# Expert loop of the MoE stage: per-engine round loop regrouped into an outer loop of four-trip groups with an inner loop

A Trainium2 kernel in raw Bass, reviewed for correctness before it was run.

## The reference

~~~python
import math
import jax, jax.numpy as jnp
from jax import lax
import numpy as np
D_MODEL = 1024
BATCH = 1
SEQ = 1024
DEPTH = 1
D_MIX = D_MODEL
D_ATTN = D_MIX // 2
D_POOL = D_MIX - D_ATTN
N_DIFF_HEADS = 4
DIFF_QK_DIM = D_ATTN // (2 * N_DIFF_HEADS)
DIFF_V_DIM = 2 * DIFF_QK_DIM
POOL_WINDOWS = (2, 4, 8, 16)
N_POOL_GROUPS = len(POOL_WINDOWS)
POOL_GROUP_DIM = D_POOL // N_POOL_GROUPS
D_IN_PROJ = 3 * D_ATTN + D_POOL
N_EXPERTS = 32
TOP_K = 4
D_FF = D_MODEL
SWIGLU_LIMIT = 7.0
SWIGLU_ALPHA = 1.702
Q_BLOCK = 128
MOE_BLOCK = 128
RMS_EPS = 1e-5
kernel_name = "hymba_style_diffattn_pool_moe_block"
def rmsnorm(x, g):
    xf = x.astype(jnp.float32)
    y = xf * lax.rsqrt(jnp.mean(xf * xf, axis=-1, keepdims=True) + RMS_EPS)
    return (y * g.astype(jnp.float32)).astype(x.dtype)
def diff_attention(q, k, v, lam, subln_g, lambda_init):
    B, S, H, _, DK = q.shape
    nb = S // Q_BLOCK
    qb = jnp.moveaxis(q.reshape(B, nb, Q_BLOCK, H, 2, DK), 1, 0)
    key_pos = jnp.arange(S)
    scale = DK ** -0.5
    def one_block(args):
        i, q_i = args
        q_pos = i * Q_BLOCK + jnp.arange(Q_BLOCK)
        s = jnp.einsum('bqhmd,bkhmd->bhmqk', q_i, k,
                       preferred_element_type=jnp.float32) * scale
        causal = key_pos[None, :] <= q_pos[:, None]
        s = jnp.where(causal, s, -jnp.inf)
        p = jax.nn.softmax(s, axis=-1)
        a = p[:, :, 0] - lam * p[:, :, 1]
        return jnp.einsum('bhqk,bkhd->bqhd', a.astype(v.dtype), v)
    o = lax.map(one_block, (jnp.arange(nb), qb))
    o = jnp.moveaxis(o, 0, 1).reshape(B, S, H, DIFF_V_DIM)
    o = rmsnorm(o, subln_g) * (1.0 - lambda_init)
    return o.reshape(B, S, H * DIFF_V_DIM)
def multiscale_pool(u, w_pool, b_pool, pool_scale):
    B, S, _ = u.shape
    uf = u.astype(jnp.float32).reshape(B, S, N_POOL_GROUPS, POOL_GROUP_DIM)
    csum = jnp.cumsum(uf, axis=1)
    pos1 = jnp.arange(1, S + 1)
    outs = []
    for g, w in enumerate(POOL_WINDOWS):
        c = csum[:, :, g]
        c_prev = jnp.pad(c, ((0, 0), (w, 0), (0, 0)))[:, :S]
        cnt = jnp.minimum(pos1, w).astype(jnp.float32)[None, :, None]
        outs.append((c - c_prev) / cnt - uf[:, :, g])
    z = jnp.stack(outs, axis=2).astype(u.dtype)
    y = jnp.einsum('bsgc,gcd->bsgd', z, w_pool) + b_pool
    return y.reshape(B, S, D_POOL) * pool_scale
def moe(h, router_w, router_b, w_gate, b_gate, w_up, b_up, w_down, b_down):
    T = h.shape[0]
    logits = (h @ router_w + router_b).astype(jnp.float32)
    top_vals, top_idx = lax.top_k(logits, TOP_K)
    gates = jax.nn.softmax(top_vals, axis=-1)
    A = T * TOP_K
    flat_e = top_idx.reshape(A)
    flat_tok = jnp.arange(A, dtype=jnp.int32) // TOP_K
    flat_g = gates.reshape(A)
    order = jnp.argsort(flat_e)
    sorted_e = flat_e[order]
    counts = jnp.bincount(flat_e, length=N_EXPERTS)
    padded = ((counts + MOE_BLOCK - 1) // MOE_BLOCK) * MOE_BLOCK
    group_start = jnp.cumsum(counts) - counts
    padded_end = jnp.cumsum(padded)
    padded_start = padded_end - padded
    dest = padded_start[sorted_e] + (jnp.arange(A) - group_start[sorted_e])
    n_blocks = (A + N_EXPERTS * (MOE_BLOCK - 1) + MOE_BLOCK - 1) // MOE_BLOCK
    P = n_blocks * MOE_BLOCK
    slot_tok = jnp.zeros((P,), jnp.int32).at[dest].set(flat_tok[order])
    slot_gate = jnp.zeros((P,), jnp.float32).at[dest].set(flat_g[order])
    block_expert = jnp.clip(
        jnp.searchsorted(padded_end, jnp.arange(n_blocks) * MOE_BLOCK, side='right'),
        0, N_EXPERTS - 1)
    def expert_block(args):
        e, tok, g = args
        xb = h[tok]
        gate = jnp.minimum(xb @ w_gate[e] + b_gate[e], SWIGLU_LIMIT)
        up = jnp.clip(xb @ w_up[e] + b_up[e], -SWIGLU_LIMIT, SWIGLU_LIMIT)
        act = gate * jax.nn.sigmoid(SWIGLU_ALPHA * gate) * (up + 1.0)
        y = act @ w_down[e] + b_down[e]
        return y * g.astype(y.dtype)[:, None]
    ys = lax.map(expert_block, (block_expert,
                                slot_tok.reshape(n_blocks, MOE_BLOCK),
                                slot_gate.reshape(n_blocks, MOE_BLOCK)))
    return jnp.zeros_like(h).at[slot_tok].add(ys.reshape(P, h.shape[1]))
def setup_inputs(seed: int = 0) -> dict:
    key = jax.random.key(seed)
    ks = jax.random.split(key, 24)
    f32 = jnp.float32
    L = DEPTH
    def nrm(k, shape, scale):
        return jax.random.normal(k, shape, f32) * scale
    return {
        "x": nrm(ks[0], (BATCH, SEQ, D_MODEL), 1.0),
        "norm1_g": 1.0 + nrm(ks[1], (L, D_MODEL), 0.02),
        "w_in": nrm(ks[2], (L, D_MODEL, D_IN_PROJ), D_MODEL ** -0.5),
        "lambda_q1": nrm(ks[3], (L, DIFF_QK_DIM), 0.1),
        "lambda_k1": nrm(ks[4], (L, DIFF_QK_DIM), 0.1),
        "lambda_q2": nrm(ks[5], (L, DIFF_QK_DIM), 0.1),
        "lambda_k2": nrm(ks[6], (L, DIFF_QK_DIM), 0.1),
        "subln_g": 1.0 + nrm(ks[7], (L, DIFF_V_DIM), 0.02),
        "w_pool": nrm(ks[8], (L, N_POOL_GROUPS, POOL_GROUP_DIM, POOL_GROUP_DIM), POOL_GROUP_DIM ** -0.5),
        "b_pool": nrm(ks[9], (L, N_POOL_GROUPS, POOL_GROUP_DIM), 0.01),
        "pool_scale": 1.0 + nrm(ks[10], (L, D_POOL), 0.02),
        "w_out": nrm(ks[11], (L, D_MIX, D_MODEL), D_MIX ** -0.5),
        "norm2_g": 1.0 + nrm(ks[12], (L, D_MODEL), 0.02),
        "router_w": nrm(ks[13], (L, D_MODEL, N_EXPERTS), D_MODEL ** -0.5),
        "router_b": nrm(ks[14], (L, N_EXPERTS), 0.01),
        "w_gate": nrm(ks[15], (L, N_EXPERTS, D_MODEL, D_FF), D_MODEL ** -0.5),
        "b_gate": nrm(ks[16], (L, N_EXPERTS, D_FF), 0.01),
        "w_up": nrm(ks[17], (L, N_EXPERTS, D_MODEL, D_FF), D_MODEL ** -0.5),
        "b_up": nrm(ks[18], (L, N_EXPERTS, D_FF), 0.01),
        "w_down": nrm(ks[19], (L, N_EXPERTS, D_FF, D_MODEL), D_FF ** -0.5),
        "b_down": nrm(ks[20], (L, N_EXPERTS, D_MODEL), 0.01),
        "final_g": 1.0 + nrm(ks[21], (D_MODEL,), 0.02),
    }
def reference(x, norm1_g, w_in, lambda_q1, lambda_k1, lambda_q2, lambda_k2, subln_g,
              w_pool, b_pool, pool_scale, w_out, norm2_g, router_w, router_b,
              w_gate, b_gate, w_up, b_up, w_down, b_down, final_g):
    B, S, D = x.shape
    for l in range(DEPTH):
        lambda_init = 0.8 - 0.6 * math.exp(-0.3 * l)
        lam = (jnp.exp(jnp.sum(lambda_q1[l].astype(jnp.float32) * lambda_k1[l].astype(jnp.float32)))
               - jnp.exp(jnp.sum(lambda_q2[l].astype(jnp.float32) * lambda_k2[l].astype(jnp.float32)))
               + lambda_init)
        h = rmsnorm(x, norm1_g[l])
        proj = h @ w_in[l]
        q, k, v, u = jnp.split(proj, [D_ATTN, 2 * D_ATTN, 3 * D_ATTN], axis=-1)
        q = q.reshape(B, S, N_DIFF_HEADS, 2, DIFF_QK_DIM)
        k = k.reshape(B, S, N_DIFF_HEADS, 2, DIFF_QK_DIM)
        v = v.reshape(B, S, N_DIFF_HEADS, DIFF_V_DIM)
        attn_out = diff_attention(q, k, v, lam, subln_g[l], lambda_init)
        pool_out = multiscale_pool(u, w_pool[l], b_pool[l], pool_scale[l])
        x = x + jnp.concatenate([attn_out, pool_out], axis=-1) @ w_out[l]
        h = rmsnorm(x, norm2_g[l])
        y = moe(h.reshape(B * S, D), router_w[l], router_b[l], w_gate[l], b_gate[l],
                w_up[l], b_up[l], w_down[l], b_down[l])
        x = x + y.reshape(B, S, D)
    return rmsnorm(x, final_g)
_drawn_inputs = setup_inputs
def setup_inputs(seed=0):
    import zlib
    import numpy as np
    out = dict(_drawn_inputs(seed))
    spreads = {}
    factors = {'lambda_q2': 34.365,
     'b_gate': 8.0,
     'b_up': 22.425,
     'b_down': 8.0,
     'final_g': 7.554,
     'b_pool': 2.893}
    for name, (base, spread) in spreads.items():
        noise = np.random.default_rng([zlib.crc32(name.encode()), seed]).standard_normal(out[name].shape)
        drawn = base * np.exp(spread * noise) if base else spread * noise
        out[name] = __import__('jax').numpy.asarray(drawn.astype(out[name].dtype))
    for name, factor in factors.items():
        out[name] = (out[name] * factor).astype(out[name].dtype)
    return out
~~~

## The kernel before

This version passed the check below.

Parts that the change does not touch are left out, as marked.

~~~python
import numpy as np
import concourse.bass as bass
import concourse.mybir as mybir
from concourse.alu_op_type import AluOpType as ALU
from contextlib import ExitStack
ACT = mybir.ActivationFunctionType
AX = mybir.AxisListType.X
F32, F32R, BF16, I32, U32 = mybir.dt.float32, mybir.dt.float32r, mybir.dt.bfloat16, mybir.dt.int32, mybir.dt.uint32
P = 128
S, D = 1024, 1024
TB, KC = S // P, D // P
D_ATTN, HEADS, DQK, DV = 512, 4, 64, 128
POOLS = 4
WMAX = 2 ** POOLS
LAMBDA_INIT = 0.8 - 0.6
EPS = 1e-5
E, TOPK = 32, 4
LIMIT, ALPHA = 7.0, 1.702
HALF = 512
SLOTS = 256
ITEMS = (S * TOPK + E * (SLOTS - 1)) // SLOTS
LEVELS = (96, 112, 120, 128, 136, 144, 152, 160, 176, 192, 224, 256)
ONE_HALF = sum(n <= P for n in LEVELS)
PAD = SLOTS
ROWS = S + PAD
GROUPS = 6
MASKED = -1e30
MAGIC = 0x5F3759DF
class Order:
    def __init__(self, eng, sem, base=0):
        self.eng, self.sem, self.n, self.base = eng, sem, 0, base
    def did(self, ins):
        self.n += 1
        ins.then_inc(self.sem, 1)
    def need(self):
        if isinstance(self.base, int) and not self.base + self.n:
            return
        self.eng.wait_ge(self.sem, self.base + self.n)
def bcast(ap, n):
    return ap.unsqueeze(2).broadcast_to([ap.shape[0], ap.shape[1], n])
def repeat(ap, n):
    return ap.unsqueeze(1).broadcast_to([ap.shape[0], n, ap.shape[1]])
def rsqrt_mean(eng, order, out, sums, tmp, n, extra=1.0):
    v, t, y = tmp[:, 0], tmp[:, 1], tmp[:, 2]
    order.need()
    order.did(eng.tensor_scalar(v, sums, 1.0 / n, EPS, ALU.mult, ALU.add))
    order.need()
    order.did(eng.tensor_scalar(y.bitcast(I32), v.bitcast(I32), -0.5, float(MAGIC), ALU.mult, ALU.add))
    for step in range(3):
        order.need()
        order.did(eng.tensor_tensor(t, y, y, ALU.mult))
        order.need()
        order.did(eng.tensor_tensor(t, t, v, ALU.mult))
        order.need()
        order.did(eng.tensor_scalar(t, t, -0.5, 1.5, ALU.mult, ALU.add))
        order.need()
        order.did(eng.tensor_tensor(y, y, t, ALU.mult))
    order.need()
    order.did(eng.tensor_scalar(out, y, float(extra), None, ALU.mult))
def mixer(nc, d, keep, rows):
    with ExitStack() as ctx:
        sb = lambda name, shape, dt=F32: ctx.enter_context(nc.sbuf_tensor(name, shape, dt))
        sem = lambda name: ctx.enter_context(nc.semaphore(name))
        ps = ctx.enter_context(nc.psum_tensor("ps_mixer", [P, 8, HALF], F32))
        x = sb("x", [P, TB, D])
        xn = sb("xn", [P, TB, D])
        hT = sb("hT", [P, KC, S])
        qkT = sb("qkT", [P, 2, HEADS, S])
        v = sb("v", [P, TB, D_ATTN])
        uT = sb("uT", [P, POOLS, S])
        ring = sb("w_ring", [P, 2, KC, HALF])
        g2 = sb("g2", [P, D])
        mask = sb("mask", [P, P])
        wp = sb("wp", [P, POOLS, P])
        rw = sb("rw", [P, KC, E])
        rb = sb("rb", [P, E])
        vec_rows = sb("vec_rows", [17, P])
        vec = sb("vec", [P, 17])
        lam_in = sb("lam_in", [P, 4, DQK])
        lam = sb("lam", [P, 8])
        ss = sb("ss", [P, TB])
        rstd = sb("rstd", [P, TB])
        tmp = sb("tmp", [P, 3, TB])
        inv_i = sb("inv_i", [P, WMAX], I32)
        inv = sb("inv", [P, 5, WMAX])
        o_rms = sb("o_rms", [P, 5, HEADS])
        soft = sb("soft", [P, 8, 2])
        r0 = sb("r0", [P, 2, HEADS])
        ident = keep.ident
        junk = uT[:, 3]
        pool_a, pool_b = xn[:, 0], xn[:, 1]
        probs = xn[:, 2:6]
        comb = xn[:, 6:8]
        combT = [a.rearrange("p (k t) -> p k t", t=P) for a in (xn[:, 1], uT[:, 0])]
        ot = xn[:, 0, HALF:D]
        o4 = ot.rearrange("p (h t) -> p h t", h=HEADS)
        o_sq = xn[:, 0, 0:HALF].rearrange("p (h t) -> p h t", h=HEADS)
        mixT, h2T = hT, qkT.rearrange("p a h s -> p (a h) s")
        g_in = vec[:, 0:8]
        b_pool, s_pool, g_sub = vec[:, 8:12], vec[:, 12:16], vec[:, 16:17]
        x_in = [sem(f"x_in{b}") for b in range(TB)]
        vec_in, lam_ld, g2_in, wp_in, rw_in, rb_in = (sem(n) for n in ("vec_in", "lam_ld", "g2_in", "wp_in", "rw_in", "rb_in"))
        w_in = [sem(f"w_in{i}") for i in range(6)]
        zeroed, zero_st = sem("zeroed"), [sem(f"zero_st{i}") for i in range(4)]
        consts, squares, normed, vec_ready = sem("consts"), sem("squares"), sem("normed"), sem("vec_ready")
        vec_mm, job_done, lam_exp = sem("vec_mm"), sem("job_done"), sem("lam_exp")
        ev = {"act": sem("ev_act"), "dve": sem("ev_dve")}
        order_s, pool_s, lam_s = sem("order_s"), sem("pool_s"), sem("lam_s")
        pooled = sem("pooled")
        scored, biased, exped, combined = sem("scored"), sem("biased"), sem("exped"), sem("combined")
        turned, turn_ev, o_done, o_out, o_norm, oT_done, mixed = (sem(n) for n in ("turned", "turn_ev", "o_done", "o_out", "o_norm", "oT_done", "mixed"))
        x1_ready, h2_ready, sq2 = (sem(n) for n in ("x1_ready", "h2_ready", "sq2"))
        st = [sem(f"st{i}") for i in range(2 * TB)]
        jobs = [("norm", q, k, "act" if k % 2 else "dve") for q in range(2) for k in range(KC)]
        jobs += [(w, h, q, "act" if q else "dve") for w in ("q", "k", "u") for h in range(4) for q in range(2)]
        jobs += [("v", b, 0, "act") for b in range(TB)]
        jobs += [("pool", g, q, "dve") for g in range(POOLS) for q in range(2)]
        first_out = len(jobs)
        outs = [("out", b, n, "dve") for b in range(TB) for n in range(2)]
        norm2 = [[("norm2", q, k, "act" if k % 2 else "dve") for k in range(KC)] for q in range(2)]
        router = [("router", q, 0, "dve") for q in range(2)]
        jobs += outs[:12] + norm2[0] + outs[12:] + router[:1] + norm2[1] + router[1:]
        tile_of = {"q": 0, "k": 1, "u": 2, "v": 3}
        def emptied(n):
            who = jobs[n][3]
            return who, sum(j[3] == who for j in jobs[:n + 1])
        units = [(i, h) for i in range(TB) for h in range(HEADS)]
        turns = [sum(-(-(i + 1) // 4) for i, h in units[:u]) for u in range(len(units) + 1)]
        with nc.Block() as block:
            @block.sync
            def _(sp):
                sp.dma_start(vec_rows[0:8, :], d["norm1_g"].rearrange("a (k p) -> (a k) p", p=P)).then_inc(vec_in, 16)
                sp.dma_start(vec_rows[8:12, :], d["b_pool"].rearrange("a g p -> (a g) p")).then_inc(vec_in, 16)
                sp.dma_start(vec_rows[12:16, :], d["pool_scale"].rearrange("a (g p) -> (a g) p", p=P)).then_inc(vec_in, 16)
                sp.dma_start(vec_rows[16:17, :], d["subln_g"]).then_inc(vec_in, 16)
                for b in range(TB):
                    sp.dma_start(x[:, b, :], d["x"][0, b * P:(b + 1) * P, :]).then_inc(x_in[b], 16)
                for t, c in enumerate((0, 1, 3, 2)):
                    if t >= 2:
                        sp.wait_ge(job_done, 16 + 8 * (t - 1))
                    sp.dma_start(ring[:, t % 2], d["w_in"][0, :, c * HALF:(c + 1) * HALF].rearrange(
                        "(k p) n -> p k n", p=P)).then_inc(w_in[t], 16)
                for n in range(2):
                    sp.wait_ge(job_done, 16 + 8 * (n + 3))
                    sp.dma_start(ring[:, n], d["w_out"][0, :, n * HALF:(n + 1) * HALF].rearrange(
                        "(k p) n -> p k n", p=P)).then_inc(w_in[4 + n], 16)
                for b in range(TB):
                    sp.wait_ge(x1_ready, 2 * (b + 1))
                    sp.dma_start(rows.x1[b * P:(b + 1) * P, :], x[:, b, :]).then_inc(st[b], 16)
                for b in range(TB):
                    sp.wait_ge(h2_ready, b + 1)
                    sp.dma_start(rows.h2[b * P:(b + 1) * P, :], xn[:, b, :]).then_inc(st[TB + b], 16)
                for s in st:
                    sp.wait_ge(s, 16)
            @block.gpsimd
            def _(pool):
                pool.memset(ident[:, :], 0.0).then_inc(consts, 1)
                pool.memset(mask[:, :], 0.0).then_inc(consts, 1)
                pool.iota(inv_i[:, :], [[1, WMAX]], base=1, channel_multiplier=0).then_inc(consts, 1)
# ... lines 160 to 170 left out
                for z in zero_st:
                    pool.wait_ge(z, 16)
                pool.sem_inc(zeroed, 1)
                o = Order(pool, pool_s)
                for i in range(TB):
# ... lines 176 to 266 left out
            def _(dve):
# ... lines 268 to 281 left out
                for g in range(POOLS):
                    o.did(dve.tensor_scalar(inv[:, g, :], inv[:, 4, :], 1.0 / 2 ** (g + 1), None, ALU.max))
                for first, end in ((0, 2), (2, 4), (4, 8)):
                    dve.wait_ge(squares, end)
                    c = slice(first, end)
                    rsqrt_mean(dve, o, rstd[:, c], ss[:, c], tmp[:, :, c], D)
                    o.need()
                    for b in range(first, end):
                        dve.tensor_scalar(xn[:, b, :], x[:, b, :], rstd[:, b:b + 1], None, ALU.mult).then_inc(normed, 1)
                dve.wait_ge(lam_exp, 1)
# ... lines 292 to 408 left out
            def _(pe):
# ... lines 410 to 504 left out
                for n in range(first_out, len(jobs)):
# ... lines 506 to 513 left out
                    elif what == "router":
                        last = max(m for m in range(n) if jobs[m][:2] == ("norm2", a))
                        pe.wait_ge(ev["dve"], emptied_no_out(last - 1)[1])
                        pe.wait_ge(ev["act"], emptied_no_out(last)[1])
                        pe.wait_ge(rw_in, 16)
                        for t in range(4):
# ... lines 520 to 527 left out
def routing(nc, d, keep, rows, r):
    with ExitStack() as ctx:
        sb = lambda name, shape, dt=F32: ctx.enter_context(nc.sbuf_tensor(name, shape, dt))
        sem = lambda name: ctx.enter_context(nc.semaphore(name))
        ps = ctx.enter_context(nc.psum_tensor("ps_routing", [P, 4, HALF], F32))
# ... lines 533 to 549 left out
        meta_st, meta_ld = sem("meta_st"), sem("meta_ld")
        with nc.Block() as block:
            @block.gpsimd
            def _(pool):
# ... lines 554 to 597 left out
            def _(dve):
# ... lines 599 to 627 left out
                    gate_k = gates[:, :, k:k + 1].broadcast_to([P, TB, E])
                    if k == 0:
                        o.did(dve.tensor_copy(member[:, :, :], hit[:, :, :]))
                        o.did(dve.tensor_tensor(gate[:, :, :], hit[:, :, :], gate_k, ALU.mult))
                    else:
                        o.did(dve.tensor_tensor(member[:, :, :], member[:, :, :], hit[:, :, :], ALU.add))
                        o.need()
                        o.did(dve.tensor_tensor(hit[:, :, :], hit[:, :, :], gate_k, ALU.mult))
                        o.need()
                        o.did(dve.tensor_tensor(gate[:, :, :], gate[:, :, :], hit[:, :, :], ALU.add))
                o.need()
                dve.sem_inc(member_ready, 1)
                for c in range(3):
                    o.need()
                    o.did(dve.tensor_copy(r.gate[:, :, c, :], gate[:, :, :]))
                    if c < 2:
                        o.need()
                        o.did(dve.tensor_tensor(gate[:, :, :], gate[:, :, :], r.gate[:, :, c, :], ALU.subtract))
                o.did(dve.memset(off[:, 0, :], 0.0))
                dve.wait_ge(rank_mm, 1)
                for b in range(TB):
                    o.need()
                    o.did(dve.tensor_tensor(off[:, b + 1, :], off[:, b, :], ps[:, 1, b * E:(b + 1) * E], ALU.add))
                counts = off[:, TB, :]
                o.need()
                o.did(dve.tensor_tensor(r.slot[:, :, :], ps[:, 0, 0:TB * E].rearrange("p (b e) -> p b e", e=E),
                                        off[:, 0:TB, :], ALU.add))
                o.did(dve.tensor_scalar(blocks[:, :], counts, 0.0, None, ALU.is_gt))
                for m in range(1, -(-S // SLOTS)):
                    o.need()
                    o.did(dve.scalar_tensor_tensor(blocks[:, :], counts, float(m * SLOTS), blocks[:, :], ALU.is_gt, ALU.add))
                o.need()
                o.did(dve.tensor_tensor_scan(ends[:, :], ones_e[:, :], blocks[:, :], 0.0, ALU.mult, ALU.add))
                o.need()
                o.did(dve.tensor_tensor(starts[:, :], ends[:, :], blocks[:, :], ALU.subtract))
                o.need()
                o.did(dve.tensor_scalar(prod[:, :], starts[:, :], float(SLOTS), 1.0, ALU.mult, ALU.add))
                o.need()
                o.did(dve.tensor_tensor(r.slot[:, :, :], r.slot[:, :, :], repeat(prod[:, :], TB), ALU.add))
                o.need()
                o.did(dve.tensor_tensor(r.slot[:, :, :], r.slot[:, :, :], member[:, :, :], ALU.mult))
                o.need()
                o.did(dve.tensor_scalar(r.slot[:, :, :], r.slot[:, :, :], -1.0, None, ALU.add))
                o.did(dve.tensor_scalar(hit_e[:, :], ends[:, :], small[:, 0:1], None, ALU.is_le))
                o.need()
                o.did(dve.reduce_sum(item[:, 0:1], hit_e[:, :], axis=AX))
                o.need()
                o.did(dve.tensor_scalar(hit_e[:, :], iota_e[:, :], item[:, 0:1], None, ALU.is_equal))
                o.need()
                o.did(dve.tensor_tensor(prod[:, :], hit_e[:, :], counts, ALU.mult))
                o.need()
                o.did(dve.reduce_sum(item[:, 1:2], prod[:, :], axis=AX))
                o.need()
                o.did(dve.tensor_tensor(prod[:, :], hit_e[:, :], starts[:, :], ALU.mult))
                o.need()
                o.did(dve.reduce_sum(item[:, 2:3], prod[:, :], axis=AX))
                o.need()
                o.did(dve.tensor_tensor(item[:, 3:4], item[:, 2:3], small[:, 0:1], ALU.subtract))
                o.need()
                o.did(dve.scalar_tensor_tensor(item[:, 4:5], item[:, 3:4], float(SLOTS), item[:, 1:2], ALU.mult, ALU.add))
                o.need()
                o.did(dve.tensor_scalar(item[:, 5:6], item[:, 4:5], 0.0, None, ALU.is_gt))
                o.did(dve.tensor_scalar(above[:, :], steps[:, :], item[:, 4:5], None, ALU.is_lt))
                o.need()
                o.did(dve.reduce_sum(item[:, 7:8], above[:, :], axis=AX))
                o.need()
                o.did(dve.tensor_tensor(item[:, 5:6], item[:, 5:6], item[:, 7:8], ALU.add))
                o.need()
                o.did(dve.tensor_scalar(item[:, 6:7], item[:, 0:1], float(E - 1), None, ALU.min))
                o.need()
                o.did(dve.tensor_copy(meta_i[:, 0:1], item[:, 5:6]))
                o.did(dve.tensor_copy(meta_i[:, 1:2], item[:, 6:7]))
                o.did(dve.tensor_copy(meta_i[:, 2:3], ends[:, E - 1:E]))
                o.need()
                dve.sem_inc(meta_ready, 1)
                dve.wait_ge(bias_mm, 1)
                o.did(dve.tensor_copy(r.bias[:, 0:2].rearrange("p i m e -> p (i m e)"), ps[:, 2, :]))
                o.did(dve.tensor_copy(r.bias[:, 2].rearrange("p m e -> p (m e)"), ps[:, 3, 0:KC * E]))
                o.need()
def experts(nc, d, keep, rows, r):
    with ExitStack() as ctx:
        sb = lambda name, shape, dt=F32: ctx.enter_context(nc.sbuf_tensor(name, shape, dt))
        sem = lambda name: ctx.enter_context(nc.semaphore(name))
        ps = ctx.enter_context(nc.psum_tensor("ps_experts", [P, 8, HALF], F32))
        w = [sb(f"w_tile{g}", [P, KC, HALF]) for g in range(GROUPS)]
        onehot = sb("onehot", [P, TB, SLOTS], BF16)
        slot_col = sb("slot_col", [P, TB])
        tab_next, tab_now, tab_last = (sb(n, [P, 4], I32) for n in ("tab_next", "tab_now", "tab_last"))
        found, idx_f = sb("found", [P, 2, 6]), sb("idx_f", [P, 4, 2])
        bias = sb("bias_now", [P, 3, KC])
        xg = sb("xg", [P, 2, D])
        xT = sb("xT", [P, KC, SLOTS])
        gt, ut, sg = (sb(n, [P, 4, SLOTS]) for n in ("gt", "ut", "sg"))
        aT = sb("aT", [P, KC, SLOTS])
        yT = sb("yT", [P, KC, SLOTS])
        y = sb("y", [P, 2, D])
        pair = [ps[:, 2 * i:2 * i + 2, :].rearrange("p a (b n) -> p (a b) n", n=SLOTS) for i in range(3)]
        PAIR = (0, 1, 2, 0, 2, 1)
        side = 6
        def pair_free_at(j, g):
            before = [h for h in range(-GROUPS, g) if PAIR[h % GROUPS] == PAIR[g]][-1]
            return j * GROUPS + before + 4
        def turn_bank(q):
            return ps[:, (side, side + 1, 2, 3)[q], :].rearrange("p (a n) -> p a n", a=2)
        w_ready = [sem(f"w_ready{g}") for g in range(GROUPS)]
        onehot_ready, idx_mm, idx_ready = sem("onehot_ready"), sem("idx_mm"), sem("idx_ready")
        gathered, scattered, rows_out = sem("gathered"), sem("scattered"), sem("rows_out")
        xT_mm, xT_ready, group_done, pair_free = sem("xT_mm"), sem("xT_ready"), sem("group_done"), sem("pair_free")
        g_ready, sg_ready, a_ready = sem("g_ready"), sem("sg_ready"), sem("a_ready")
        back_mm, y_ready, tab_ready, order_s, passed = sem("back_mm"), sem("y_ready"), sem("tab_ready"), sem("order_e"), sem("passed")
        def level(eng, n):
            return eng.value_load(r.meta[0:1, 0, bass.ds(n, 1)] if not isinstance(n, int) else r.meta[0:1, 0, n:n + 1],
                                  min_val=0, max_val=len(LEVELS))
        def levels(eng, j):
            return nc.values_load_multi_w_load_instructions(r.meta[0:1, 0, bass.ds(j, 3)], [eng.engine], min_val=0,
                                                            max_val=len(LEVELS))[1]
        def expert(eng, n):
            return eng.value_load(r.meta[0:1, 1, bass.ds(n, 1)] if not isinstance(n, int) else r.meta[0:1, 1, n:n + 1],
                                  min_val=0, max_val=E - 1)
        def at_level(eng, lv, body, lo=1, hi=len(LEVELS)):
            if lo == hi:
                body(LEVELS[lo - 1])
                return
            mid = (lo + hi) // 2
            with eng.If(lv > mid):
                at_level(eng, lv, body, mid + 1, hi)
            with eng.Else():
                at_level(eng, lv, body, lo, mid)
        def halves(eng, lv, body):
            with eng.If(lv > ONE_HALF):
                body(2)
            with eng.Else():
                body(1)
        def rounds(eng, body):
            last = eng.value_load(r.meta[0:1, 2, 1:2], min_val=1, max_val=ITEMS)
            with eng.Fori(0, ITEMS + 1) as j:
                with eng.If(j <= last):
                    body(j)
                    eng.sem_inc(passed, 1)
        def hold(eng, s, value):
            eng.wait_ge(s, value)
            eng.sem_inc(passed, 1)
        sources = [(d["w_gate"], 0), (d["w_up"], 0), (d["w_gate"], 1), (d["w_up"], 1), (d["w_down"], 0), (d["w_down"], 1)]
        with nc.Block() as block:
            @block.sync
            def _(sp):
                def load(e, g):
                    src, c = sources[g]
                    at = src[0, bass.ds(e, 1), :, c * HALF:(c + 1) * HALF].rearrange("o (k p) n -> p (o k) n", p=P)
                    sp.dma_start(w[g][:, :, :], at).then_inc(w_ready[g], 16)
                e0 = expert(sp, 1)
                for g in range(GROUPS):
                    if g == 1:
                        sp.wait_ge(gathered, 32)
                    load(e0, g)
                def body(j):
                    lv, e = level(sp, j + 2), expert(sp, j + 2)
                    with sp.If(lv > 0):
                        for g in range(GROUPS):
                            sp.wait_ge(group_done, j * GROUPS + g + 1)
                            load(e, g)
                rounds(sp, body)
            @block.gpsimd
            def _(pool):
                def gather(j, n_halves):
                    for h in range(n_halves):
                        pool.indirect_dma_start(out=xg[:, h, :], out_offset=None, in_=rows.h2[:, :],
                                                in_offset=bass.IndirectOffsetOnAxis(ap=tab_next[:, h:h + 1].bitcast(U32), axis=0)
                                                ).then_inc(gathered, 32 // n_halves)
                def scatter(j, n_halves):
                    for h in range(n_halves):
                        hold(pool, y_ready, j * 2 + h + 1)
                        pool.indirect_dma_start(out=rows.x1[:, :],
                                                out_offset=bass.IndirectOffsetOnAxis(ap=tab_last[:, h:h + 1].bitcast(U32), axis=0),
                                                in_=y[:, h, :], in_offset=None, compute_op=ALU.add
                                                ).then_inc(scattered, 32 // n_halves)
                pool.sem_inc(rows_out, 1)
                hold(pool, idx_ready, 1)
                halves(pool, level(pool, 1), lambda nh: gather(-1, nh))
                def body(j):
                    last_lv, next_lv = level(pool, j), level(pool, j + 2)
                    with pool.If(next_lv > 0):
                        hold(pool, idx_ready, j + 2)
                        hold(pool, xT_mm, j * 4 + 4)
                        halves(pool, next_lv, lambda nh: gather(j, nh))
                    with pool.If(last_lv > 0):
                        hold(pool, tab_ready, j + 1)
                        halves(pool, last_lv, lambda nh: scatter(j, nh))
                        hold(pool, scattered, j * 32)
                    pool.sem_inc(rows_out, 1)
                rounds(pool, body)
            @block.scalar
            def _(act):
                act.sem_inc(y_ready, 2)
                def turn_in(j, nh):
                    for q in range(4):
                        act.wait_ge(xT_mm, (j + 1) * 4 + q + 1)
                        act.copy(xT[:, 2 * q:2 * q + 2, 0:nh * P], turn_bank(q)[:, :, 0:nh * P]).then_inc(xT_ready, 1)
                def sigmoid(j, nh, c):
                    act.wait_ge(g_ready, j * 2 + c + 1)
                    act.activation(sg[:, :, 0:nh * P], gt[:, :, 0:nh * P], ACT.Sigmoid, scale=ALPHA).then_inc(sg_ready, 1)
                def back(j, h, count):
                    act.wait_ge(tab_ready, j + 1)
                    act.wait_ge(back_mm, j * 2 + h + 1)
                    act.wait_ge(rows_out, j + 1)
                    act.activation(y[:, h, :].rearrange("p (a n) -> p a n", a=2), ps[:, side:side + 2, :], ACT.Copy,
                                   scale=tab_last[:, 2 + h:3 + h].bitcast(F32)).then_inc(y_ready, count)
                halves(act, level(act, 1), lambda nh: turn_in(-1, nh))
                def body(j):
                    last_lv, lv, next_lv = levels(act, j)
                    with act.If(lv > 0):
                        halves(act, lv, lambda nh: sigmoid(j, nh, 0))
                    with act.If(last_lv > 0):
                        with act.If(last_lv > ONE_HALF):
                            back(j, 0, 1)
                        with act.Else():
                            back(j, 0, 2)
                    with act.If(lv > 0):
                        halves(act, lv, lambda nh: sigmoid(j, nh, 1))
                    with act.If(last_lv > ONE_HALF):
                        back(j, 1, 1)
                    with act.If(next_lv > 0):
                        halves(act, next_lv, lambda nh: turn_in(j, nh))
                rounds(act, body)
            @block.vector
            def _(dve):
                dve.sem_inc(pair_free, 3)
                STEPS = 3 + 11 + 6 + 2 + 2
                o = Order(dve, order_s)
                def match(j):
                    e = expert(dve, j + 2)
                    o.did(dve.tensor_copy(slot_col[:, :], r.slot[:, :, bass.ds(e, 1)].rearrange("p b o -> p (b o)")))
                    o.did(dve.tensor_copy(r.tok_gate[:, :, 2:5], r.gate[:, :, :, bass.ds(e, 1)].rearrange("p b c o -> p b (c o)")))
                    step = 0.0 if isinstance(j, int) else float(SLOTS)
                    o.did(dve.tensor_scalar(r.iota[:, :], r.iota[:, :], step, None, ALU.add))
                    o.need()
                    for b in range(TB):
                        o.did(dve.tensor_scalar(onehot[:, b, :], r.iota[:, :], slot_col[:, b:b + 1], None, ALU.is_equal))
                    o.need()
                    dve.sem_inc(onehot_ready, 1)
                def table(j):
                    token, empty, gate_sum = idx_f[:, 0], idx_f[:, 1], idx_f[:, 2]
                    dve.wait_ge(idx_mm, j + 2)
                    o.did(dve.tensor_copy(found[:, :, :].rearrange("p h c -> p (h c)"), ps[:, side, 0:12]))
                    o.need()
                    o.did(dve.tensor_tensor(token, found[:, :, 0], found[:, :, 1], ALU.add))
                    o.did(dve.tensor_tensor(gate_sum, found[:, :, 2], found[:, :, 3], ALU.add))
                    o.need()
                    o.did(dve.tensor_scalar(empty, token, 0.0, None, ALU.is_equal))
                    o.did(dve.tensor_tensor(tab_next[:, 2:4].bitcast(F32), gate_sum, found[:, :, 4], ALU.add))
                    o.need()
                    o.did(dve.tensor_tensor(empty, empty, r.pad[:, :], ALU.mult))
                    o.need()
                    dve.scalar_tensor_tensor(tab_next[:, 0:2], empty, -1.0, token, ALU.add, ALU.add).then_inc(idx_ready, 1)
                    hold(dve, idx_ready, j + 2)
                def gate_in(j, n, c):
                    dve.wait_ge(group_done, j * GROUPS + 2 * c + 1)
                    dve.tensor_tensor(gt[:, :, 0:n], pair[PAIR[2 * c]][:, :, 0:n], bcast(bias[:, 0, 4 * c:4 * c + 4], n),
                                      ALU.add).then_inc(pair_free, 1)
                    dve.wait_ge(pair_free, j * GROUPS + 2 * c + 4)
                    dve.tensor_scalar(gt[:, :, 0:n], gt[:, :, 0:n], LIMIT, None, ALU.min).then_inc(g_ready, 1)
                def up_in(j, n, c):
                    dve.wait_ge(sg_ready, j * 2 + c + 1)
                    o.did(dve.tensor_tensor(sg[:, :, 0:n], gt[:, :, 0:n], sg[:, :, 0:n], ALU.mult))
                    dve.wait_ge(group_done, j * GROUPS + 2 * c + 2)
                    dve.tensor_tensor(ut[:, :, 0:n], pair[PAIR[2 * c + 1]][:, :, 0:n], bcast(bias[:, 1, 4 * c:4 * c + 4], n),
                                      ALU.add).then_inc(pair_free, 1)
                    dve.wait_ge(pair_free, j * GROUPS + 2 * c + 5)
                    o.did(dve.tensor_scalar(ut[:, :, 0:n], ut[:, :, 0:n], LIMIT, -LIMIT, ALU.min, ALU.max))
                    o.need()
                    dve.scalar_tensor_tensor(aT[:, 4 * c:4 * c + 4, 0:n], ut[:, :, 0:n], 1.0, sg[:, :, 0:n], ALU.add,
                                             ALU.mult).then_inc(a_ready, 1)
                def down_in(j, n, c):
                    dve.wait_ge(group_done, j * GROUPS + c + 5)
# ... lines 902 to 909 left out
                first_steps = o.n
                def body(j):
                    lv, next_lv = level(dve, j + 1), level(dve, j + 2)
                    e = expert(dve, j + 1)
# ... lines 914 to 922 left out
                    o.need()
                    dve.sem_inc(tab_ready, 1)
                    with dve.If(next_lv > 0):
                        match(j)
                        table(j)
                    with dve.Else():
                        dve.sem_inc(order_s, 11 + 6)
                    def item(n):
                        restart(3 + 11 + 6)
# ... lines 932 to 936 left out
                        assert o.n == STEPS
                    with dve.If(lv > 0):
                        at_level(dve, lv, item)
                rounds(dve, body)
            @block.tensor
            def _(pe):
# ... lines 943 to 981 left out
                def back_first(j, last_lv, next_lv):
                    with pe.If(last_lv > 0):
                        hold(pe, pair_free, j * GROUPS + 3)
                        hold(pe, y_ready, j * 2)
                        with pe.If(next_lv > 0):
                            hold(pe, idx_ready, j + 2)
                        with pe.If(last_lv > ONE_HALF):
                            back(j, 0, 1)
                        with pe.Else():
                            back(j, 0, 2)
                def back_second(j, last_lv):
                    with pe.If(last_lv > ONE_HALF):
                        hold(pe, y_ready, j * 2 + 1)
                        back(j, 1, 1)
                pe.sem_inc(back_mm, 2)
                index(-1)
                halves(pe, level(pe, 1), lambda nh: turn_in(-1, nh))
                def body(j):
                    last_lv, lv, next_lv = levels(pe, j)
                    def item(n):
                        pe.wait_ge(xT_ready, j * 4 + 4)
                        product(j, 0, n, xT)
                        with pe.If(next_lv > 0):
                            index(j)
                        product(j, 1, n, xT)
# ... lines 1007 to 1009 left out
                        product(j, 3, n, xT)
                        with pe.If(next_lv > 0):
                            halves(pe, next_lv, lambda nh: turn_in(j, nh))
                        product(j, 4, n, aT)
                        with pe.If(next_lv > 0):
                            hold(pe, xT_ready, j * 4 + 8)
                        product(j, 5, n, aT)
                    with pe.If(lv > 0):
                        at_level(pe, lv, item)
                    with pe.Else():
                        back_first(j, last_lv, next_lv)
                        back_second(j, last_lv)
                rounds(pe, body)
def final(nc, d, keep, rows, out):
    with ExitStack() as ctx:
        sb = lambda name, shape, dt=F32: ctx.enter_context(nc.sbuf_tensor(name, shape, dt))
        sem = lambda name: ctx.enter_context(nc.semaphore(name))
# ... lines 1027 to 1029 left out
        g_in, squares, ready, normed, order_s = sem("gf_in"), sem("squares_f"), sem("ready_f"), sem("normed_f"), sem("order_f")
        with nc.Block() as block:
            @block.sync
            def _(sp):
# ... lines 1034 to 1056 left out
            def _(pool):
                o = Order(pool, order_s)
                for pair in range(TB // 2):
# ... lines 1060 to 1062 left out
                    o.need()
                    pool.sem_inc(normed, 1)
class Rows:
    def __init__(self, nc):
        self.x1 = nc.dram_tensor("x1_rows", (ROWS, D), F32, kind="Internal").ap()
        self.h2 = nc.dram_tensor("h2_rows", (ROWS, D), F32, kind="Internal").ap()
        self.meta = nc.dram_tensor("meta_rows", (3, P), I32, kind="Internal").ap()
# ... lines 1070 to 1082 left out
def build(nc, d, out):
    rows = Rows(nc)
    with ExitStack() as ctx:
        sb = lambda name, shape, dt=F32: ctx.enter_context(nc.sbuf_tensor(name, shape, dt))
# ... lines 1087 to 1092 left out
INPUTS = ["x", "norm1_g", "w_in", "lambda_q1", "lambda_k1", "lambda_q2", "lambda_k2", "subln_g", "w_pool", "b_pool",
          "pool_scale", "w_out", "norm2_g", "router_w", "router_b", "w_gate", "b_gate", "w_up", "b_up", "w_down",
          "b_down", "final_g"]
def kernel(**inputs):
    import concourse.bacc as bacc
    from concourse.bass_utils import run_bass_kernel_spmd
    nc = bacc.Bacc("TRN2", target_bir_lowering=False, num_devices=1)
    arrays, d = {}, {}
    for name in INPUTS:
        a = np.ascontiguousarray(inputs[name])
        arrays["in_" + name] = a
        d[name] = nc.dram_tensor("in_" + name, a.shape, mybir.dt.from_np(a.dtype), kind="ExternalInput").ap()
    out = nc.dram_tensor("out", (1, S, D), F32, kind="ExternalOutput").ap()
# ... lines 1106 to 1109 left out
~~~

## The change

Each engine runs one round per expert item and, until now, compared `j` with the item count `last` in every round. The change tests only once per group of `TOGETHER = 4` rounds: an outer loop steps by four, checks `first <= last`, and an inner loop runs `body(first + i)` four times. Rounds past the last item should do nothing, because the routing table gives them level 0 and the bodies guard their work with `If(lv > 0)` tests. This saves a compare and branch per round on every engine, along with the trailing increment of `passed`.

~~~diff
--- before.py
+++ after.py
@@ -20,8 +20,9 @@
 SLOTS = 256
 ITEMS = (S * TOPK + E * (SLOTS - 1)) // SLOTS
 LEVELS = (96, 112, 120, 128, 136, 144, 152, 160, 176, 192, 224, 256)
 ONE_HALF = sum(n <= P for n in LEVELS)
+TOGETHER = 4
 PAD = SLOTS
 ROWS = S + PAD
 GROUPS = 6
 MASKED = -1e30
@@ -759,12 +760,12 @@
             with eng.Else():
                 body(1)
         def rounds(eng, body):
             last = eng.value_load(r.meta[0:1, 2, 1:2], min_val=1, max_val=ITEMS)
-            with eng.Fori(0, ITEMS + 1) as j:
-                with eng.If(j <= last):
-                    body(j)
-                    eng.sem_inc(passed, 1)
+            with eng.Fori(0, -(-(ITEMS + 1) // TOGETHER) * TOGETHER, TOGETHER) as first:
+                with eng.If(first <= last):
+                    with eng.Fori(0, TOGETHER) as i:
+                        body(first + i)
         def hold(eng, s, value):
             eng.wait_ge(s, value)
             eng.sem_inc(passed, 1)
         sources = [(d["w_gate"], 0), (d["w_up"], 0), (d["w_gate"], 1), (d["w_up"], 1), (d["w_down"], 0), (d["w_down"], 1)]
~~~

## The check

The check is the build for the chip, then a run in the instruction-level simulator with its race detector on. The run must end, and the outputs must be finite and agree with the reference within bounds. The ways it can end:

A. it passes
B. a data race: two accesses to the same memory (SBUF, PSUM or DRAM) that nothing orders, a PSUM bank conflict among them
C. a semaphore race: a wait that different increments can meet, or an increment or clear that is not ordered with a wait and can change what the wait sees
D. deadlock or hang: instructions wait on each other for ever, whether the build finds the cycle, the simulator stops, or the run times out
E. NaN or inf turns up in an output or on the way
F. wrong values: finite, but they differ from the reference by more than the check allows
G. a read of memory that was never written or still holds another tile's data, or an access out of bounds
H. the build refuses the kernel: no space, an operand or instruction that the hardware rules do not allow, or a check of the builder such as low-precision accumulation
I. the chip stops the program with an error

## The review, before the run

**Which trips now run.** `ITEMS = (4096 + 32*255)//256 = 47`, so the outer loop covers 0..47, as before. With N items (`last` = N), the old loop ran j = 0..N. The new one runs j = 0..4*floor(N/4)+3. Trip N has `last_lv > 0`, `lv = 0`, `next_lv = 0`. Trips N+1 and later are new, with all three levels 0. They exist unless N mod 4 is 3.

**Likely N.** 4096 assignments over 32 experts average 128 each, against `SLOTS = 256`. N is therefore 32, or a little more if some expert exceeds 256 tokens. For N = 32 the new trips are 33, 34 and 35.

**Table contents past the end.** For an item past the end, `hit_e` matches no expert. Then `item[:, 4:5]` is at most 0, and both `is_gt` and `above` give 0, so the level is 0. The expert is clamped by `min` with `E - 1`. The highest column read is 47+2 = 49, inside the 129 columns of `r.meta`. Safe.

**SP, ACT, PE on an empty trip.** SP guards its loads with `If(lv > 0)`. ACT guards every step. PE takes the `Else`, where `back_first` and `back_second` are guarded by `last_lv`. No waits and no increments occur. Safe.

**GpSimd on an empty trip.** Only `pool.sem_inc(rows_out, 1)` runs. ACT waits on `rows_out` only when `last_lv > 0`, so the increment is harmless to ACT.

**`passed`.** No visible wait uses it, and every visible wait in the bodies is followed by an instruction of its own. Dropping the increment looks harmless.

**DVE and `order_s`: the least trusted place.** The DVE body is not a no-op at level 0. Its head always runs and ends in `o.need()` and `dve.sem_inc(tab_ready, 1)`. `Order.need` waits for `base + n`. The semaphore is never reset, so `base` must advance by `STEPS` per trip. `STEPS = 3 + 11 + 6 + 2 + 2 = 24`: head 3, `match` 11, `table` 6, and two `o.did` in each of the two `up_in` calls.

- If `next_lv` is 0, the missing 17 are supplied: `dve.sem_inc(order_s, 11 + 6)`.
- If `lv` is 0, the missing 4 are not supplied. `with dve.If(lv > 0): at_level(dve, lv, item)` has no `Else`, and `rounds(dve, body)` follows directly.

Trip N therefore adds 3 + 17 = 20, not 24. That was harmless while trip N was the last.

In trip N+1 the base is `first_steps + 24*(N+1)`, while the semaphore stands at `first_steps + 24*N + 20`, which is 4 short. The head's three instructions can raise it only to base − 1. The shown `o.need()` before `tab_ready` wants base + 3. Only DVE's own later instructions increment `order_s`, so DVE waits on itself for ever. An earlier `need` in the omitted head would stall even sooner. With N = 32 this is trip 33.

The other engines finish their rounds, since trip 32 released `tab_ready` before the stall. The experts block cannot close, and `final` never starts. The Trainium skill page "Debugging Trainium Hangs" lists an unsatisfiable semaphore wait as a kernel-level cause of hangs.

**Races.** Real items run in the same order with the same waits. The overwrite of `tab_last` in trip N+1 depends on omitted head waits, but the count shortage stops DVE at or near that point.

**Build.** The nested `Fori` and the two-register index `first + i` cost a register and some arithmetic per engine. Nothing shown forbids them.

**Numerics.** Unchanged for real items.

**What could rescue it.** N = 35 would leave no extra trip; that needs about three experts above 256 tokens. The omitted DVE head could also count differently, but `restart(3 + 11 + 6)` and `assert o.n == STEPS` argue against that.

Chances: A 6%, B 2%, C 2%, D 84%, E 0%, F 1%, G 1%, H 4%, I 0%.

Forecast: D.

## The result

The version deadlocked.

~~~text
DeadlockException: Deadlock detected!
simulate(): machine quiescent with 6 timeline(s) still parked — deadlock:
  core 0 I-10272: parked on DeviceAcquire { device: Engine { engine: DVE, component: WAIT_STAGE }, role: OTHER, parts: DeviceParts { mask: 65535, mode: 0 } }
  core 0 I-4361: parked on SemWait { wait: SyncWait { sync_type: semaphore, id: 201, ant_name: Some("order_e"), wait_mode: sem_ge_reg, wait_value: None, wait_reg: Some("DVE_tmp_4358") }, receive_overhead_ns: 7 }
  core 0 I-9989: parked on SemWait { wait: SyncWait { sync_type: semaphore, id: 97, ant_name: Some("barrier_Pool_Activation_PE_DVE_SP_release"), wait_mode: sem_ge_imm, wait_value: Some(1), wait_reg: None }, receive_overhead_ns: 4 }
  core 0 I-9991: parked on SemWait { wait: SyncWait { sync_type: semaphore, id: 97, ant_name: Some("barrier_Pool_Activation_PE_DVE_SP_release"), wait_mode: sem_ge_imm, wait_value: Some(1), wait_reg: None }, receive_overhead_ns: 12 }
  core 0 I-9995: parked on SemWait { wait: SyncWait { sync_type: semaphore, id: 97, ant_name: Some("barrier_Pool_Activation_PE_DVE_SP_release"), wait_mode: sem_ge_imm, wait_value: Some(1), wait_reg: None }, receive_overhead_ns: 0 }
  core 0 I-9997: parked on SemWait { wait: SyncWait { sync_type: semaphore, id: 96, ant_name: Some("barrier_Pool_Activation_PE_DVE_SP_gather"), wait_mode: sem_ge_imm, wait_value: Some(4), wait_reg: None }, receive_overhead_ns: 8 }
  Core 0: DVE waits for an instruction of its own.
  The program has branches, so an instruction said to be still to come may never run.
  Core 0: DVE is stuck at I-4361 (TensorCopy, kernel.py:921): order_e (Sem201) is 809 and must be >= 813. DVE I-4355 (TensorCopy, kernel.py:919) adds 1 on each pass of its loop, and DVE is stuck in that loop at I-4361; 68 more instructions would add to it.
  Core 0: ACT is stuck at I-9989 (EventSemaphore, just before kernel.py:1044): barrier_Pool_Activation_PE_DVE_SP_release (Sem97) is 0 and must be >= 1. PL I-9998 (EventSemaphore, just before kernel.py:47) would add 4, but comes 1 instruction after I-9997, where PL is stuck; 1 more instruction would add to it.
  Core 0: SP is stuck at I-9995 (EventSemaphore, just before kernel.py:1036): barrier_Pool_Activation_PE_DVE_SP_release (Sem97) is 0 and must be >= 1. PL I-9998 (EventSemaphore, just before kernel.py:47) would add 4, but comes 1 instruction after I-9997, where PL is stuck; 1 more instruction would add to it.
[cut]
~~~

## The repair

A later version passed the same check. Against the failing version:

~~~diff
--- before.py
+++ after.py
@@ -932,18 +932,20 @@
                         restart(3 + 11 + 6)
                         for c in range(2):
                             gate_in(j, n, c)
                             up_in(j, n, c)
                         for c in range(2):
                             down_in(j, n, c)
                         assert o.n == STEPS
                     with dve.If(lv > 0):
                         at_level(dve, lv, item)
+                    with dve.Else():
+                        dve.sem_inc(order_s, 4)
                 rounds(dve, body)
             @block.tensor
             def _(pe):
                 def product(j, g, n, rhs):
                     order = [(m, k) for m in range(4) for k in range(KC)]
                     if g == 4:
                         order = [(m, k) for k0 in (0, KC // 2) for m in (0, 2) for k in range(k0, k0 + KC // 2)] + order[KC:2 * KC] + order[3 * KC:]
                         pe.wait_ge(a_ready, j * 2 + 1)
                     pe.wait_ge(w_ready[g], j * 16 + 16)
~~~

## Why

**The fault.** The change runs rounds that the old loop never ran. The DVE body's count on `order_s` does not balance in a round whose `lv` is 0.

`Order.need` waits for `self.base + self.n`, so every trip relies on each earlier trip having added the same amount. That amount is `STEPS = 3 + 11 + 6 + 2 + 2`, which is 24. A skipped `match` and `table` are made up by `dve.sem_inc(order_s, 11 + 6)`. A skipped `item` is not: `with dve.If(lv > 0):` has no `Else`. The skipped `o.did` calls are two in each `up_in`, run for two values of `c`, so 4.

With N items, trip N has `lv` 0 and adds 3 + 17 = 20. In the old loop, `with eng.If(j <= last):` made trip N the last one, so nobody waited on the missing 4. The new `with eng.Fori(0, TOGETHER) as i:` runs on to the end of the group. Unless N mod 4 is 3, trip N+1 exists and its base is 4 higher than the semaphore can account for.

**The message.** It reads "order_e (Sem201) is 809 and must be >= 813". The gap is exactly those 4.

The stuck instruction, I-4361 at kernel.py:921, lies in the head of the DVE body, ahead of `dve.sem_inc(tab_ready, 1)`. After it in code order come `match`, `table` and `item`, which hold most of the body's increments. I-4355 at line 919 stands before it and has already added its 1 for this trip. The 4 increments belong to the end of the previous trip and were skipped. Every increment of `order_s` in the code shown is on DVE's own stream, and those still to come stand at or behind the waiter. Hence "DVE waits for an instruction of its own."

The static count fits too. The body holds 3 + 17 increments, 4 for each of 12 levels, and one `sem_inc`. That makes 69: I-4355 and "68 more". The tool's counting rule is not shown.

SP, ACT and Pool are parked at a barrier beyond the rounds; Pool waits for `barrier_Pool_Activation_PE_DVE_SP_gather` to reach 4. I-9991 is by elimination PE's. These are consequences of DVE never arriving.

**The repair.** It adds `with dve.Else():` and `dve.sem_inc(order_s, 4)`. A round without an item now adds 3 + 17 + 4 = 24, however many such rounds follow. This is a cure and does not merely quiet the check. The increment stands in for work that was really skipped. In a round where both levels are 0, the head's `o.need()` has already waited for the instructions in flight. Everything else in the hunk is unchanged context. The grouped loop and the dropped `passed` increment stay as they were, and that version passed, so neither was the fault in itself.

Going back to the test in every round should also remove the extra trips.

**Not settled.** The tool names no trip. Let F be the count before the loop and k the head steps done in the stuck trip. Then 809 = F + 24N + 20 + k. With N = 32, F + k is 21. `match` and `table` before the loop would give F = 17, so the left-out lines must supply the rest. N = 32 is plausible but not counted out. The instruction behind I-10272 is not shown either; it is parked on DVE's wait stage.

## On a chip

It would very likely hang on a chip too, because in the code shown no other engine raises `order_s` and DVE's remaining increments sit behind its own wait. The Trainium skill page "Debugging Trainium Hangs" counts unsatisfiable semaphore waits among the kernel-level causes of hangs. No run on a chip is shown.

## The review in hindsight

The review was right in both cause and letter. The deciding step was to ask, for each branch of the DVE body, what an untaken branch leaves uncounted: "If `lv` is 0, the missing 4 are not supplied." It then checked whether a trip follows the short one and found that the new loop provides it.

The run bears out its details. The semaphore is 4 short, DVE waits on itself, and the other engines are past their rounds. Its remark that an earlier `need` in the omitted head would stall sooner also holds, since the stop is at kernel.py:921, before the `o.need()` it used for its arithmetic. Its judgement that dropping the `passed` increment is harmless agrees with the repaired version, which passes without it.

Its trip number, 33, rests on N = 32, and the tool text does not confirm that. There is no real flaw beyond this.

## What to carry to other kernels

When a loop change lets extra, supposedly empty iterations run, count what each engine adds to every running semaphore in such an iteration and compare it with what the wait base advances by. Where an `If` surrounds counted increments, check that the untaken branch balances the count, for example with an `Else` that supplies the same number, unless no later wait depends on it. Check too that such a stand-in increment, which marks no completed instruction, cannot let a wait pass while counted work is still in flight. A shortage in the last iteration can stay hidden until a later wait depends on it, so a version that passed does not show that the count balances.
